# A change to a kernel

A Trainium2 kernel in raw Bass. Each change is traced through the code before it is run; then its result is given, and at the end why.

## The inputs

From the reference program:

~~~python
D_MODEL = 1024
BATCH = 1
SEQ = 512
DEPTH = 2
GLA_HEADS = 4
GLA_DK = D_MODEL // 2 // GLA_HEADS
GLA_DV = D_MODEL // GLA_HEADS
GLA_GATE_RANK = 16
GLA_TAU = 16.0
GLA_CHUNK = 64
SWA_HEADS = 16
SWA_KV_HEADS = 2
SWA_HD = 64
WINDOW = 128
SWA_BLOCK = 128
N_BUCKETS = 32
MAX_DISTANCE = 128
PEER_HEADS = 8
PEER_NKEYS = 128
PEER_NEXPERTS = PEER_NKEYS * PEER_NKEYS
PEER_QDIM = 256
PEER_TOPK = 16
PEER_TOKEN_BLOCK = 128
EPS = 1e-6
GLA_QK_W = GLA_HEADS * GLA_DK
GLA_V_W = GLA_HEADS * GLA_DV
SWA_Q_W = SWA_HEADS * SWA_HD
SWA_KV_W = SWA_KV_HEADS * SWA_HD
SPLIT_SIZES = (GLA_QK_W, GLA_QK_W, GLA_V_W, GLA_GATE_RANK, GLA_V_W, SWA_Q_W, SWA_KV_W, SWA_KV_W, D_MODEL, D_MODEL)
IN_W = GLA_QK_W * 2 + GLA_V_W * 2 + GLA_GATE_RANK + SWA_Q_W + SWA_KV_W * 2 + D_MODEL * 2
kernel_name = 'hybrid_gla_swa_peer_block'
_drawn_inputs = setup_inputs
def setup_inputs(seed: int = 0) -> dict:
    key = jax.random.key(seed)
    ks = jax.random.split(key, 21)
    f32 = jnp.float32
    nrm = lambda k, shape, s: jax.random.normal(k, shape, f32) * s
    L, D = DEPTH, D_MODEL
    return {
        'x': nrm(ks[0], (BATCH, SEQ, D), 1.0),
        'c': nrm(ks[1], (BATCH, D), 1.0),
        'w_ada': nrm(ks[2], (L, D, 6 * D), 0.5 * D ** -0.5),
        'b_ada': nrm(ks[3], (L, 6 * D), 0.02),
        'norm1_g': 1.0 + nrm(ks[4], (L, D), 0.02),
        'w_in': nrm(ks[5], (L, D, IN_W), D ** -0.5),
        'gla_gate_w2': nrm(ks[6], (L, GLA_GATE_RANK, GLA_QK_W), GLA_GATE_RANK ** -0.5),
        'gla_gate_b': nrm(ks[7], (L, GLA_QK_W), 0.1),
        'gla_norm_g': 1.0 + nrm(ks[8], (L, GLA_DV), 0.02),
        'swa_qnorm_g': 1.0 + nrm(ks[9], (L, SWA_HD), 0.02),
        'swa_knorm_g': 1.0 + nrm(ks[10], (L, SWA_HD), 0.02),
        'swa_sinks': nrm(ks[11], (L, SWA_HEADS), 0.5),
        'rel_bias': nrm(ks[12], (N_BUCKETS, SWA_HEADS), 0.2),
        'w_up_a': nrm(ks[13], (L, GLA_V_W, D), GLA_V_W ** -0.5),
        'w_up_b': nrm(ks[14], (L, SWA_Q_W, D), SWA_Q_W ** -0.5),
        'w_out': nrm(ks[15], (L, D, D), D ** -0.5),
        'norm2_g': 1.0 + nrm(ks[16], (L, D), 0.02),
        'peer_wq': nrm(ks[17], (L, D, PEER_HEADS * PEER_QDIM), D ** -0.5),
        'peer_subkeys': nrm(ks[18], (L, 2, PEER_NKEYS, PEER_QDIM // 2), (PEER_QDIM // 2) ** -0.5),
        'peer_u': nrm(ks[19], (L, PEER_NEXPERTS, D), D ** -0.5),
        'peer_v': nrm(ks[20], (L, PEER_NEXPERTS, D), 1.0),
    }
def setup_inputs(seed=0):
    import zlib
    import numpy as np
    out = dict(_drawn_inputs(seed))
    spreads = {}
    factors = {'gla_norm_g': 3.495, 'swa_qnorm_g': 7.51, 'swa_knorm_g': 6.515, 'swa_sinks': 53.692}
    for name, (base, spread) in spreads.items():
        noise = np.random.default_rng([zlib.crc32(name.encode()), seed]).standard_normal(out[name].shape)
        drawn = base * np.exp(spread * noise) if base else spread * noise
        out[name] = __import__('jax').numpy.asarray(drawn.astype(out[name].dtype))
    for name, factor in factors.items():
        out[name] = (out[name] * factor).astype(out[name].dtype)
    return out
~~~

## The kernel

This version passes the check below. Parts that the changes do not touch are left out, as marked.

~~~python
from contextlib import ExitStack
import numpy as np
import concourse.bass as bass
from concourse import mybir
ALU = mybir.AluOpType
ACT = mybir.ActivationFunctionType
F32 = mybir.dt.float32
F32R = mybir.dt.float32r
U32 = mybir.dt.uint32
AX_X = mybir.AxisListType.X
P = 128
DEPTH, SEQ, D = 2, 512, 1024
TT = SEQ // P
KC = D // P
GH, DK, DV, CHUNK = 4, 128, 256, 64
SH, HD = 16, 64
# ... lines 17 to 30 left out
BAND_BANKS = (0, 1, 4, 5, 6, 7)
# ... lines 32 to 41 left out
N_ADA1 = 2 * KC
N_ADA2 = N_ADA - N_ADA1
RAW = 4
ORDER_OF = []
for _l in range(DEPTH):
    _o = [("w", m) for m in range(U_MIXA + 4)]
    for _h in range(SH):
        _o += [("a", N_ADA1 + 2 * _h), ("a", N_ADA1 + 2 * _h + 1)] + ([("w", U_MIXA + 4 + _h)] if _h < 14 else [])
# ... lines 50 to 55 left out
START = [sum(len(o) for o in ORDER_OF[:_l]) for _l in range(DEPTH + 1)]
PLACE = [{u: START[_l] + p for p, u in enumerate(ORDER_OF[_l])} for _l in range(DEPTH)]
SLOT = [{u: p - NK * _l for u, p in PLACE[_l].items()} for _l in range(DEPTH)]
COLUMN_UNITS = ([(m, "act") for m in range(U_Q, U_V)] + [(m, "act") for m in range(U_SQ, U_MIXA)]
# ... lines 60 to 62 left out
DONE = {}
# ... lines 64 to 67 left out
C_IDENT, C_IOTA, C_SCAN, C_CAUSAL, C_HEADS, C_ONES, N_CONST = 0, 128, 256, 768, 896, 1024, 1152
C_TOKEN = C_HEADS + 64
V_N1, V_N2, V_BADA, V_GB, V_QN, V_KN, N_COLS = 0, 8, 16, 64, 68, 69, 70
def constants():
# ... lines 72 to 81 left out
    c[:, C_ONES:C_ONES + P] = 1.0
# ... lines 83 to 104 left out
class Chain:
    def __init__(self, eng, sem):
        self.eng, self.sem, self.n, self.off = eng, sem, 0, 0
# ... lines 108 to 114 left out
    def leave(self, count):
        assert self.n == self.per, self.n
        self.off, self.n = 0, self.saved + count * self.per
def trunk(nc, stream, x_in, c_in, cols_in, rows_in, w2_in, sub_in, rel_in, onehot_in, mask_in, const_in,
          out):
    band_d = nc.dram_tensor("band_bias", (SH, P * 384), F32, kind="Internal").ap()
# ... lines 121 to 128 left out
    raw = at("raw", 16, [P, RAW, 1024])
# ... lines 130 to 133 left out
    const = at("const", 80, [P, N_CONST])
    grow = at("grow", 84.5, [P, 2, D])
    cols = at("cols", 92.5, [P, DEPTH, N_COLS])
    rows = at("rows", 93.0625, [P, DV + SH])
# ... lines 138 to 141 left out
    ada_first = at("ada_first", Z + 32, [P, N_ADA1, 1024])
# ... lines 143 to 222 left out
    raw_more = at("raw_more", 48, [P, RING - RAW, 1024])
# ... lines 224 to 229 left out
    y0 = at("y0", Z + 84, [P, D])
    down = [at(f"down{b}", Z + 88 + 4 * b, [P, D]) for b in range(VB)]
    rel = at("rel", Z + 96, [P, SH])
    onehot = at("onehot", Z + 96.5, [P, 384])
    mask_s = at("mask_s", Z + 98, [P, 384])
    band = at("band", 48, [P, SH, 384])
    ident = const[:, C_IDENT:C_IDENT + P]
    iota = const[:, C_IOTA:C_IOTA + P]
    with ExitStack() as ctx:
        ps = ctx.enter_context(nc.psum_tensor("ps", [P, 8, 512], F32))
        def sem(name):
# ... lines 241 to 247 stand in the diff
        band_mm, band_out, band_stored, bias_free = sem("band_mm"), sem("band_out"), sem("band_stored"), sem("bias_free")
        bias_loaded = [sem(f"bias_loaded{b}") for b in range(4)]
        silu_ready, diag_ready, grow_mm = sem("silu_ready"), sem("diag_ready"), sem("grow_mm")
        sumsq, meansq, rstd, xn_ready, xT_mm, hf_ready, hhi_ready, h_ready = (
            sem("sumsq"), sem("meansq"), sem("rstd"), sem("xn_ready"), sem("xT_mm"), sem("hf_ready"),
            sem("hhi_ready"), sem("h_ready"))
        hf_act = sem("hf_act")
        x_ready, root_mm, spread_ready = sem("x_ready"), sem("root_mm"), sem("spread_ready")
        gate_mm, soft, decay, decay_exp, keys_ready, tail_mm, tail_ready = (
            sem("gate_mm"), sem("soft"), sem("decay"), sem("decay_exp"),
            sem("keys_ready"), sem("tail_mm"), sem("tail_ready"))
# ... lines 259 to 289 left out
        def ada_count(l, n):
            return N_ADA1 + l * N_ADA + (n - N_ADA1 if n >= N_ADA1 else N_ADA2 + n) + 1
        def down_raw(n):
            return raw[:, n % RING, :] if n % RING < RAW else raw_more[:, n % RING - RAW, :]
# ... lines 294 to 300 left out
        def _(sp):
            def load(place, b):
                sp.dma_start(raw[:, b, :], stream[bass.ds(place, 1)].rearrange("o p f -> p (o f)")
                             ).then_inc(raw_loaded[b], 16)
            def load_split(l, m, b):
                sp.wait_ge(lo_ready, m + (l * U_VE - RAW + 1))
                load(m + (PLACE[l]["w", 0 + U_U] - U_U + N_ADA1), b)
            def load_down(l, n):
                if n < RAW:
                    sp.wait_ge(lo_ready, (l + 1) * U_VE - RAW + n + 1)
# ... lines 311 to 314 left out
                sp.dma_start(down_raw(n), stream[N_ADA1 + PLACE[l]["w", U_VE] + n]).then_inc(down_loaded[n % RING], 16)
            def copy_down(l, n):
                unit = stream[N_ADA1 + PLACE[l]["w", U_VE] + n].rearrange("p (k c) -> p k c", k=2)
# ... lines 318 to 321 left out
            def load_listed(l, first, last):
                for p in range(first, last):
                    slot = SLOT[l][ORDER_OF[l][p]]
                    if p < RAW and l:
                        sp.wait_ge(down_lo, l * NK - RING + p + 1)
                    elif p >= RAW:
                        kind, k = ORDER_OF[l][p - RAW]
                        if kind == "w":
                            sp.wait_ge(lo_ready, l * U_VE + k + 1)
                        else:
                            sp.wait_ge(ada_used, ada_count(l, k))
                    load(N_ADA1 + START[l] + p, slot % RAW)
# ... lines 334 to 362 stand in the diff
                def load_bias(h):
                    sp.dma_start(bias_s[:, h % 4, :], band_d[h, P - 1:P - 1 + P * 383].rearrange(
                        "(q s) -> q s", s=383)[:, 0:256]).then_inc(bias_loaded[h % 4], 16)
                sp.wait_ge(bias_free, l * 13 + 1)
                sp.dma_start(silu_row[:], c_in).then_inc(c_loaded, 16)
                for h in range(4):
                    load_bias(h)
                at_head = swa + RAW
                for h in range(SH - 4):
                    load_listed(l, at_head, at_head + 3)
                    at_head += 3
                    sp.wait_ge(bias_free, l * 13 + h + 2)
                    load_bias(h + 4)
                queries = PLACE[l]["w", U_WQ + RAW] - START[l]
                load_listed(l, at_head, queries)
                sp.wait_ge(h_ready, (2 * l + 2) * KC)
                sp.dma_start(sub_raw[:], sub_in[l]).then_inc(sub_loaded, 16)
                load_listed(l, queries, queries + RAW)
                for n in range(queries, NK):
                    copy_down(l, n)
                with sp.Fori(U_WQ // RAW + 2, (U_U + 124) // RAW) as i:
                    for b in range(RAW):
                        load_split(l, i * RAW + b, b)
# ... lines 386 to 401 left out
                for n in range(125, NK):
                    load_split(l, U_U + n, n % RAW)
                for n in range(RAW):
# ... lines 405 to 407 left out
                for n in range(RAW, RING):
# ... lines 409 to 422 left out
        def _(act):
            step = Chain(act, act_step)
            def copy(o, i):
                return act.activation(o, i, ACT.Copy)
            def split_at(l, m, r, s, b):
                act.wait_ge(raw_loaded[b], (r + 1) * 16)
                act.wait_ge(unit_used, used(l, m) - 2)
                copy(w_hi[:, s, :], raw[:, b, :]).then_inc(hi_ready, 1)
            def split_next(l, m):
                slot = SLOT[l]["w", m]
                split_at(l, m, slot // RAW, m % 2, slot % RAW)
            def split_early(l, m):
                slot = SLOT[l]["w", m]
                act.wait_ge(raw_loaded[slot % RAW], (slot // RAW + 1) * 16)
                copy(w_hi[:, m, :], raw[:, slot % RAW, :]).then_inc(hi_ready, 1)
            def load_sqrt():
                act.activation(spare[:], const[:, C_ONES:C_ONES + 1], ACT.Sqrt)
            def split_down(l, n):
                act.wait_ge(down_loaded[n % RING], 16 * (l * (NK // RING) + n // RING + 1))
                act.wait_ge(unit_used, used(l, U_VE + n - SPLITS if n >= SPLITS else U_VE - 2 + min(n, 1)))
                copy(down_hi(n), down_raw(n)).then_inc(hi_ready, 1)
# ... lines 444 to 450 left out
            def after_unit(l, m):
                act.wait_ge(unit_used, used(l, m))
                split_next(l, m + 2)
# ... lines 454 to 459 left out
                elif m in (U_V + 3, U_V + 7):
                    dh = (m - U_V) // 4
                    copy(v_g[:, :, dh * 512:dh * 512 + 512], ps[:, 4:8, :]).then_inc(row_done, 1)
# ... lines 463 to 468 left out
                elif m == U_SV:
                    column_out(l, m, vT_s[:])
                elif m in range(U_MIXA, U_MIXB, 2):
                    c = (m - U_MIXA) // 2
                    if c >= 2:
                        act.wait_ge(col_dve, l * DVE_DONE + c - 1)
                    column_out(l, m, sig_a[:, c % 2, :], ACT.Sigmoid)
                elif m in range(U_MIXB, U_OUT, 2):
                    c = (m - U_MIXB) // 2
                    if c >= 2:
                        act.wait_ge(col_dve, l * DVE_DONE + 8 + c - 1)
# ... lines 480 to 485 stand in the diff
                        act.wait_ge(x_ready, (k - 1) * TT + tt + 1)
                    act.activation(ps[:, 2:4, :], x[:, tt, :].rearrange("p (a b) -> p a b", a=2), ACT.Square,
                                   accum_out=small[:, tt:tt + 1]
                                   ).then_inc(sumsq, 1)
                    act.wait_ge(sumsq, k * TT + tt + 1)
# ... lines 491 to 503 stand in the diff
                        act.wait_ge(h_ready, k * KC + c - 3)
                    act.activation(hf[:, c % 4, :], ps[:, 4 + c % 4, :], ACT.Identity,
                                   scale=mod[:, scale0 + c:scale0 + c + 1], bias=mod[:, shift0 + c:shift0 + c + 1]
                                   ).then_inc(hf_act, 1)
                def upper(c):
                    if c % 2:
                        act.wait_ge(hf_act, k * 4 + c // 2 + 1)
                    else:
                        act.wait_ge(hf_ready, k * 4 + c // 2 + 1)
                    copy(h_hi[:, c, :], hf[:, c % 4, :]).then_inc(hhi_ready, 1)
                for c in range(0, KC, 2):
                    upper(c)
                    if c == 0:
                        scaled(1)
                    upper(c + 1)
                    if c + 3 < KC:
                        scaled(c + 3)
            def transposed_hi(dst, count):
                for c in range(KC):
                    act.wait_ge(tr_mm, count + c + 1)
# ... lines 524 to 532 stand in the diff
                    after_unit(l, m)
                for h in range(GH):
                    k = l * GH + h
                    gb = cols[:, l, V_GB + h:V_GB + h + 1]
                    act.wait_ge(gate_mm, k + 1)
                    if h:
                        act.wait_ge(keys_ready, k)
                    step(act.activation(tmp[:, 0, :], ps[:, 2 + h % 2, :], ACT.Abs, bias=gb))
                    step(act.activation(tmp[:, 0, :], tmp[:, 0, :], ACT.Exp, scale=-1.0))
                    act.activation(tmp[:, 0, :], tmp[:, 0, :], ACT.Ln, bias=1.0).then_inc(soft, 1)
                    act.wait_ge(decay, k + 1)
                    act.activation(tmp[:, 2, :], tmp[:, 1, :], ACT.Exp, scale=1.0 / GLA_TAU)
# ... lines 545 to 553 left out
                    copy(ktail[:, h], ps[:, 0, :].rearrange("p (a b) -> p a b", a=TT)).then_inc(tail_ready, 1)
# ... lines 555 to 570 left out
                def keep_pT(h):
                    k = l * SH + h
# ... lines 573 to 575 left out
                    copy(pT[:, h % 2], ps[:, 6:8, :].rearrange("p a (b c) -> p (a b) c", b=4)).then_inc(pT_ready, 1)
                act.wait_ge(c_loaded, 16 * (l + 2))
                act.activation(silu_row[:], silu_row[:], ACT.Silu).then_inc(silu_ready, 1)
                for h in range(SH):
                    s, w = h % 2, 80 + 12 * (h % 4)
                    act.wait_ge(logit_ready, l * SH + h + 1)
# ... lines 582 to 592 left out
                keep_pT(SH - 1)
# ... lines 594 to 596 left out
                for c in range(KC):
                    act.wait_ge(mixed_sum, l * KC + c + 1)
                    copy(h_hi[:, c, :], mixedT[:, c, :]).then_inc(mixed_hi, 1)
# ... lines 600 to 603 left out
                norm(2 * l + 1)
                act.wait_ge(sub_loaded, 16 * (l + 1))
                copy(sub_hi[:], sub_raw[:]).then_inc(subhi_ready, 1)
                def keep_scores(n):
                    act.wait_ge(score_mm, l * 16 + n + 1)
                    copy(scores[:, :, n, :], ps[:, 2 + n % 2, :].rearrange("p (a b) -> p a b", a=TT)
                         ).then_inc(score_ready, 1)
                for m in range(U_WQ, U_U):
                    n = m - U_WQ
                    act.wait_ge(unit_used, used(l, m))
                    split_next(l, m + 2)
                    if n >= 2:
                        act.wait_ge(score_mm, l * 16 + n - 1)
                    copy(q_hi[:, n % 2, :], ps[:, ORDER[m] % 2, :]).then_inc(qhi_ready, 1)
# ... lines 618 to 620 left out
                def experts(i, n, first, extra=None):
                    for b in range(4):
                        mm = i * n + (U_U + first + b)
                        act.wait_ge(unit_used, used(l, mm))
                        if first + b + 2 < NK:
                            split_at(l, mm + 2, i * (n // RAW) + (SLOT[l]["w", U_U] + first + b + 2) // RAW, b % 2,
                                     (b + 2) % RAW)
                        else:
                            split_down(l, first + b + 2 - NK)
                        act.wait_ge(gel_stored[b % 2], i * (n * 8) + 16 * (l * NK + first + b - b % 2) // 2 + 16)
# ... lines 631 to 633 left out
                        act.wait_ge(col_act, i * n + (l * ACT_DONE + DONE[U_U][1] + first + b))
                        act.dma_start(act_units[bass.ds(i * n + (first + b), 1)].rearrange("o j t -> j (o t)"),
# ... lines 636 to 645 left out
                for tt in range(1, TT):
                    experts(0, 4, PICK0 + 4 * (tt - 1), gate_exp(tt))
                    act.wait_ge(pick_mm, l * DT + tt)
                    copy(idxT[:, tt, 0:2, :], ps[:, 4, 0:256].rearrange("p (a b) -> p a b", a=2))
                    copy(g_round[:, tt, :], ps[:, 4, 256:384]).then_inc(ghi_ready, 1)
                def keep_upper(n):
# ... lines 652 to 656 left out
                    copy(gatebuf[:, half, :, t:t + 4], both[:, 0:8:2, :].rearrange("p t i -> p i t")
# ... lines 658 to 673 left out
                def pair_hi(j):
                    act.wait_ge(w_prod, l * 64 + j + 1)
                    copy(g_hi[:, j // 4 % 2, j % 4 * 2:j % 4 * 2 + 2, :], a_in[:, j % 4]).then_inc(w_hi_ready, 1)
# ... lines 677 to 692 left out
        def _(pool):
# ... lines 694 to 708 left out
            for l in range(DEPTH):
                for m in range(U_U):
                    split(l * N_SPLIT + m, SLOT[l]["w", m] % RAW, m % 2)
                with pool.Fori(0, NK // RAW) as i:
                    for b in range(RAW):
                        split(i * RAW + (l * N_SPLIT + U_U + b), b)
# ... lines 715 to 727 left out
        def _(pe):
            def column_unit(m, bank, s, mov_hi, mov_lo, width=P, arriving=None, before=0):
                o = ps[0:width, bank, :]
                for c in range(KC):
                    if arriving:
                        pe.wait_ge(arriving, before + c + 1)
                    w = slice(c * P, c * P + width)
# ... lines 735 to 738 left out
            def row_unit(q, bank0, hi, lo, sta_hi, sta_lo, tiles=TT, opens=True, closes=True, by_tile=False):
# ... lines 740 to 742 left out
                for kk, tt in steps:
                    w = slice(kk * 512, kk * 512 + 512)
                    t = slice(tt * P, tt * P + P)
                    first, last = opens and q == 0 and kk == 0, closes and q == 3 and kk == 1
                    o = ps[:, bank0 + tt, :]
                    pe.matmul(o, sta_hi[:, 2 * q + kk, t], hi[:, w], start=first, stop=False)
                    pe.matmul(o, sta_hi[:, 2 * q + kk, t], lo[:, w], start=False, stop=False)
                    mm = pe.matmul(o, sta_lo[:, 2 * q + kk, t], hi[:, w], start=False, stop=last)
# ... lines 751 to 753 left out
            def column(l, m, mov_hi, mov_lo, width=P, arriving=None, before=0):
                pe.wait_ge(lo_ready, l * U_VE + m + 1)
                n = ORDER[m]
                if n >= 2:
                    eng, count = DONE[COLUMN_UNITS[n - 2][0]]
                    if eng == "act":
                        pe.wait_ge(col_act, l * ACT_DONE + count)
                    else:
                        pe.wait_ge(col_dve, l * DVE_DONE + count)
# ... lines 763 to 783 left out
            def norm(k):
                for c in range(KC):
                    if c == 0:
                        pe.wait_ge(xn_ready, (k + 1) * TT)
                    if c >= 4:
                        pe.wait_ge(hf_act if c % 2 else hf_ready, k * 4 + (c - 4) // 2 + 1)
                    for tt in range(TT):
                        mm = pe.transpose(ps[:, 4 + c % 4, tt * P:(tt + 1) * P], xn[:, tt, c * P:(c + 1) * P], ident)
                    mm.then_inc(xT_mm, 1)
            def transposed(src, count):
                for c in range(KC):
                    if c >= 4:
                        pe.wait_ge(tr_done, count + c - 3)
                    for tt in range(TT):
                        mm = pe.transpose(ps[:, 4 + c % 4, tt * P:(tt + 1) * P], src[:, tt, c * P:(c + 1) * P], ident)
                    mm.then_inc(tr_mm, 1)
            pe.sem_inc(unit_used, 2)
            pe.sem_inc(hot_used, HOT)
            pe.wait_ge(consts_loaded, 16 * 11)
# ... lines 803 to 811 stand in the diff
                    unit(l, m)
                pe.wait_ge(w2_loaded, (l + 1) * 16)
                pe.wait_ge(col_act, l * ACT_DONE + DONE[U_LR][1])
                def gate(h):
                    if h >= 2:
                        pe.wait_ge(decay, l * GH + h - 1)
                    pe.matmul(ps[:, 2 + h % 2, :], w2[:, h * P:(h + 1) * P], lrT[:], start=True, stop=True
                              ).then_inc(gate_mm, 1)
                gate(0)
                for h in range(GH):
                    k = l * GH + h
# ... lines 823 to 833 left out
                def updates(l, p, half):
# ... lines 835 to 837 left out
                    for h in (2 * half, 2 * half + 1):
                        for e in range(2 if p < TT - 1 else 1):
                            r = slice(64 * e, 64 * e + 64)
# ... lines 841 to 843 left out
                for p in range(TT):
# ... lines 845 to 858 left out
                    for t in range(max(4 * p - 4, 0), min(4 * p, 10)):
                        pe.wait_ge(sq_ready, l * 10 + t + 1)
                        r, w = 32 * (t % 4), C_HEADS + 18 - 2 * (t // 4)
                        pe.matmul(ps[r:r + 32, 7, :], const[:, w:w + 32], squares[t % 6][:], start=t < 4, stop=t >= 6,
# ... lines 863 to 888 left out
                def roots(first, last):
                    for n in range(first, last):
# ... lines 891 to 893 left out
                        r = slice(32 * (t % 4), 32 * (t % 4) + 32)
                        pe.matmul(ps[:, ROOT_BANKS[n % 6], :], spread[r, t // 4, :], inv_rms[r], start=True, stop=True).then_inc(root_mm, 1)
                def logits(h):
                    if h:
                        pe.wait_ge(logit_ready, l * SH + h)
                    r = slice(HD * (h % 2), HD * (h % 2) + HD)
# ... lines 900 to 908 left out
                def probs(h):
                    pe.wait_ge(prob_ready, l * SH + h + 1)
                    if h:
                        pe.wait_ge(pT_ready, l * SH + h)
# ... lines 913 to 916 left out
                def values(h):
                    pe.wait_ge(pT_ready, l * SH + h + 1)
                    if h:
                        pe.wait_ge(os_ready, l * SH + h)
                    kv = slice(h // 8 * HD, h // 8 * HD + HD)
# ... lines 922 to 935 left out
                for h in range(SH):
                    if h < SH - 1:
# ... lines 938 to 944 left out
                values(SH - 1)
                pe.wait_ge(os_ready, (l + 1) * SH)
                transposed(o_s, l * 2 * KC + KC)
                for m in range(U_MIXB + 1, U_OUT):
                    unit(l, m)
                    if m == U_MIXB + 1:
                        pe.wait_ge(diag_ready, l + 1)
                        for j in range(16):
                            mm = pe.matmul(ps[:, 4 + j // 4, j % 4 * P:j % 4 * P + P], const[:, C_ONES:C_ONES + P],
# ... lines 954 to 963 left out
                norm(2 * l + 1)
                def score(n):
# ... lines 966 to 970 left out
                    k = slice(n % 2 * P, n % 2 * P + P)
                    for tt in range(TT):
                        t = slice(tt * P, tt * P + P)
# ... lines 974 to 983 left out
                def experts(i, n, first, extra=None):
                    for b in range(4):
                        e = i * n + (first + b)
# ... lines 987 to 1025 left out
                        row_unit(u % 4, 2 + u // 4 * DT, down_hi(u), down_low(u), g_hi[:, s], g_lo[:, s], DT, opens, closes, closes and u == 7)
                sum_group(0, 0, opens=True)
                sum_group(1, 1)
                with pe.Fori(1, 7) as i:
                    sum_group(i * 2, 0)
                    sum_group(i * 2 + 1, 1)
                sum_group(14, 0)
                sum_group(15, 1, closes=True)
        @block.vector
        def _(dve):
            step = Chain(dve, dve_step)
            tt_op = dve.tensor_tensor
# ... lines 1038 to 1045 stand in the diff
                dve.wait_ge(rstd, k + 1)
# ... lines 1047 to 1054 stand in the diff
                        if c >= 4:
                            dve.wait_ge(h_ready, k * KC + c - 3)
                        dve.tensor_scalar(hf[:, c % 4, :], ps[:, 4 + c % 4, :], mod[:, scale0 + c:scale0 + c + 1],
                                          mod[:, shift0 + c:shift0 + c + 1], ALU.mult, ALU.add).then_inc(hf_ready, 1)
                    if c:
                        norm_lo(k, c - 2)
                        norm_lo(k, c - 1)
            def norm_lo(k, c):
                dve.wait_ge(hhi_ready, k * KC + c + 1)
                tt_op(h_lo[:, c, :], hf[:, c % 4, :], h_hi[:, c, :].bitcast(F32), ALU.subtract).then_inc(h_ready, 1)
            def transposed_lo(dst, hi, count):
                for c in range(KC):
                    dve.wait_ge(tr_hi, count + c + 1)
# ... lines 1068 to 1076 stand in the diff
            def streamed_modulation(l, n):
# ... lines 1078 to 1090 stand in the diff
                step(tt_op(mod[:, w], mod[:, w], cols[:, l, V_BADA + first:V_BADA + first + count], ALU.add))
                a, v = (8, V_N1) if first == 0 else (32, V_N2)
                step(dve.scalar_tensor_tensor(out=mod[:, a:a + 8], in0=mod[:, a:a + 8], scalar=1.0,
                                              in1=cols[:, l, v:v + 8], op0=ALU.add, op1=ALU.mult))
            def decay_of(l, h):
                k = l * GH + h
                dve.wait_ge(soft, k + 1)
                step(dve.tensor_scalar(tmp[:, 1, :], ps[:, 2 + h % 2, :], cols[:, l, V_GB + h:V_GB + h + 1], 0.0,
                                       ALU.add, ALU.min))
                step(tt_op(tmp[:, 2, :], tmp[:, 1, :], tmp[:, 0, :], ALU.subtract))
                step(dve.tensor_tensor_scan(tmp[:, 1, :], const[:, C_SCAN:C_SCAN + SEQ], tmp[:, 2, :], 0.0,
                                            ALU.mult, ALU.add))
                dve.tensor_scalar(small[:, 8 + h * 8:16 + h * 8], tmp[:, 1, CHUNK - 1:SEQ:CHUNK], 1.0 / GLA_TAU, None,
                                  ALU.mult).then_inc(decay, 1)
                dve.wait_ge(decay_exp, k + 1)
                dve.scalar_tensor_tensor(out=q_g[:, h, :], in0=q_g[:, h, :], scalar=DK ** -0.5, in1=tmp[:, 2, :],
                                         op0=ALU.mult, op1=ALU.mult)
                tt_op(kinv[:, h, :], k_g[:, h, :], tmp[:, 3, :], ALU.mult)
                tt_op(k_g[:, h, :], k_g[:, h, :], tmp[:, 4, :], ALU.mult).then_inc(keys_ready, 1)
                dve.wait_ge(keys_ready, k + 1)
            def gated_a(l, c):
                m = U_MIXA + 2 * c + 1
                dve.wait_ge(unit_used, used(l, m))
                dve.wait_ge(col_act, l * ACT_DONE + DONE[m - 1][1])
# ... lines 1115 to 1121 stand in the diff
                dve.wait_ge(row_done, l * 4 + 4)
                r16 = r_g[:].rearrange("p t (h v) -> p (t h) v", h=GH)
                step(tt_op(r16, r16, rows[:, 0:DV].unsqueeze(1).to_broadcast([P, 16, DV]), ALU.mult))
                step(dve.memset(attnT[:], 0.0))
                mask = const[:, C_CAUSAL:C_CAUSAL + P].bitcast(U32).unsqueeze(1).to_broadcast([P, GH, P])
                def update(p, half):
                    dve.wait_ge(upd_mm, l * 2 * TT + 2 * p + half + 1)
                    if p:
                        dve.wait_ge(o_mm, l * TT + p)
                    for e in range(2 if p < TT - 1 else 1):
                        c = 2 * p + e
                        for h in (2 * half, 2 * half + 1):
# ... lines 1134 to 1136 left out
                            else:
                                ins = dve.scalar_tensor_tensor(out=state_at(c + 1, h), in0=state_at(c, h),
                                                               scalar=small[:, 40 + h * 8 + c:41 + h * 8 + c], in1=u,
                                                               op0=ALU.mult, op1=ALU.add)
# ... lines 1141 to 1144 left out
                for p in range(TT):
# ... lines 1146 to 1153 left out
                    if p == TT - 1:
                        dve.wait_ge(sq_mm, (l + 1) * 10)
                        step(dve.tensor_scalar(inv_rms[:], ps[:, 7, :], EPS, None, ALU.add))
# ... lines 1157 to 1160 left out
                    step(dve.tensor_scalar(small[:, 76:80], small[:, 72:76], 1.0 / DV, EPS, ALU.mult, ALU.add))
# ... lines 1162 to 1169 left out
                for g in range(4):
                    r = slice(32 * g, 32 * g + 32)
                    ins = dve.tensor_copy(spread[r].rearrange("k r (a b) -> k (r a) b", b=HD),
                                          ident[r, 32 * g:32 * g + 6].unsqueeze(2).to_broadcast([32, 6, HD]))
# ... lines 1174 to 1179 left out
                def rooted(first, last):
                    for n in range(first, last):
# ... lines 1182 to 1188 left out
                def finish(h):
                    w = 80 + 12 * (h % 4)
                    den = small[:, w + 4:w + 8]
                    dve.wait_ge(prob_ready, l * SH + h + 1)
                    step(tt_op(den, den, small[:, w + 8:w + 12], ALU.add))
                    step(dve.reciprocal(den, den))
                    dve.wait_ge(os_mm, l * SH + h + 1)
                    tt_op(o_s[:, :, h * HD:(h + 1) * HD], ps[:, 3, 0:256].rearrange("p (a b) -> p a b", a=TT),
                          den.unsqueeze(2).to_broadcast([P, TT, HD]), ALU.mult).then_inc(os_ready, 1)
                for h in range(SH):
                    k, s = l * SH + h, h % 2
# ... lines 1200 to 1205 left out
                    tt_op(logit[:, s, 0, P:2 * P], lp[:, 0, P:2 * P], bias_s[:, h % 4, P:2 * P], ALU.add)
                    step(tt_op(logit[:, s, 1:4, :], lp[:, 1:4, :], bias_s[:, h % 4, :].unsqueeze(1).to_broadcast([P, 3, 256]),
                               ALU.add))
                    if h < SH - 4:
# ... lines 1210 to 1216 left out
                    streamed_modulation(l, N_ADA1 + 2 * h)
                    streamed_modulation(l, N_ADA1 + 2 * h + 1)
# ... lines 1219 to 1222 left out
                finish(SH - 2)
                finish(SH - 1)
                transposed_lo(ob_lo, ob_hi, l * 2 * KC + KC)
                modulation(l, N_ADA1, N_ADA2, ada_count(l, N_ADA - 1))
# ... lines 1227 to 1230 left out
                for c in range(KC):
# ... lines 1232 to 1238 left out
                    tt_op(mixedT[:, c, :], mixedT[:, c, :], part[:, c % 2, :], ALU.add).then_inc(mixed_sum, 1)
# ... lines 1240 to 1248 left out
                for m in range(U_OUT, U_WQ):
                    if (m - U_OUT) % 4 == 3:
                        dh = (m - U_OUT) // 4
                        w = slice(dh * 512, dh * 512 + 512)
                        if dh == 0:
                            dve.wait_ge(unit_used, used(l, m))
                            tt_op(xadd[:], ps[:, 4:8, :], grow[:, 0, w].unsqueeze(1).to_broadcast([P, TT, 512]),
                                  ALU.mult).then_inc(row_dve, 1)
                            dve.wait_ge(row_dve, l + 1)
                            step(tt_op(x[:, :, w], x[:, :, w], xadd[:], ALU.add))
                        else:
                            for tt in range(TT):
# ... lines 1261 to 1265 left out
                                tt_op(x[:, tt, w], x[:, tt, w], xadd[:, tt, :], ALU.add).then_inc(x_ready, 1)
                dve.wait_ge(x_ready, (2 * l + 1) * TT)
                norm(2 * l + 1)
                if l < DEPTH - 1:
                    modulation(l + 1, 0, N_ADA1, ada_count(l, N_ADA1 - 1))
                dve.wait_ge(subhi_ready, l + 1)
                tt_op(sub_lo[:], sub_raw[:], sub_hi[:].bitcast(F32), ALU.subtract).then_inc(sub_ready, 1)
                def top16(vals, rest_v, tops, idx, count):
                    for j in range(count):
                        ins = dve.max(tops(j)[:, 0:8], vals(j))
                    settle(ins)
                    for j in range(count):
                        ins = dve.match_replace(rest_v(j), tops(j)[:, 0:8], vals(j), LOWEST)
                    settle(ins)
                    for j in range(count):
# ... lines 1281 to 1283 left out
                    for j in range(count):
# ... lines 1285 to 1303 left out
                def experts_of(h):
                    for tt in range(TT):
                        ins = tt_op(cand[:, tt, :].rearrange("p (a b) -> p a b", a=TOPK),
                                    top[:, tt, 2 * h, :].unsqueeze(2).to_broadcast([P, TOPK, TOPK]),
                                    top[:, tt, 2 * h + 1, :].unsqueeze(1).to_broadcast([P, TOPK, TOPK]), ALU.add)
# ... lines 1309 to 1318 left out
                iota16 = const[:, C_IOTA:C_IOTA + TOPK].unsqueeze(1).to_broadcast([P, PICKS, TOPK])
                def pick_tile(tt):
# ... lines 1321 to 1324 left out
                    tt_op(best_t, best_t, gden_t[:, 8:16].unsqueeze(2).to_broadcast([P, PH, TOPK]), ALU.subtract
# ... lines 1326 to 1328 left out
                    for side in range(2):
# ... lines 1330 to 1335 left out
                        step(tt_op(match_t[:], iota16, half_ft[:].unsqueeze(2).to_broadcast([P, PICKS, TOPK]),
# ... lines 1337 to 1339 left out
                        step(tt_op(m4, m4, t4.unsqueeze(2).to_broadcast([P, PH, TOPK, TOPK]), ALU.mult))
                        if tt > 1 and side == 0:
                            dve.wait_ge(pick_mm, l * DT + tt - 1)
                        step(dve.tensor_reduce(picked_t[:, side, :], match_t[:], AX_X, ALU.add))
                    if tt == 0:
                        step(dve.scalar_tensor_tensor(out=e_id[:], in0=picked_t[:, 0, :], scalar=float(NK),
                                                      in1=picked_t[:, 1, :], op0=ALU.mult, op1=ALU.add))
                        dve.tensor_copy(e_row[:], e_id[:])
                        step(dve.tensor_scalar(e_act[:], e_id[:], float(SEQ), const[:, C_TOKEN:C_TOKEN + 1],
                                               ALU.mult, ALU.add))
# ... lines 1350 to 1353 left out
                    step(dve.tensor_reduce(gden_t[:, 0:8], best_t, AX_X, ALU.add))
                    step(dve.reciprocal(gden_t[:, 0:8], gden_t[:, 0:8]))
                    share = gden_t[:, 0:8].unsqueeze(2).to_broadcast([P, PH, TOPK])
# ... lines 1357 to 1368 left out
                iota4 = iota.unsqueeze(1).to_broadcast([P, 4, P])
                with dve.Fori(0, DT) as tt:
                    step.enter(tt, 1)
                    step(dve.tensor_copy(pick[:], idxT[:, bass.ds(tt + 1, 1)].rearrange("p o a b -> p (o a) b")))
                    def row(n, r):
                        return pick[:, r, 4 * n:4 * n + 4].unsqueeze(2).to_broadcast([P, 4, P])
# ... lines 1375 to 1378 left out
                    def weigh(n):
                        dve.wait_ge(same_ready, tt * 32 + (l * DT * 32 + n + 1))
                        tt_op(hot_i[:, n % HOT], same_i[:, n % 2].unsqueeze(2).to_broadcast([P, 4, 2, P]),
                              pick[:, 2:4, 4 * n:4 * n + 4].rearrange("p a t -> p t a").unsqueeze(3).to_broadcast([P, 4, 2, P]),
                              ALU.mult).then_inc(hot_ready, 1)
                    def add_lower(n):
# ... lines 1385 to 1388 left out
                        tt_op(g4, both[:, 1:8:2, :].rearrange("p t i -> p i t"), g4, ALU.add).then_inc(gate_ready, 1)
# ... lines 1390 to 1417 left out
                def add_row(k):
# ... lines 1419 to 1422 left out
                    else:
                        dve.wait_ge(row_added, l * PICKS + k - 1)
                        dve.scalar_tensor_tensor(out=o, in0=row, scalar=w, in1=o, op0=ALU.mult, op1=ALU.add
# ... lines 1426 to 1434 left out
                for n in range(NK):
# ... lines 1436 to 1439 left out
                    while rows_n < PICKS and row_unit_of(rows_n) <= n:
                        if rows_n % TOPK == 0:
                            h = slice(rows_n, rows_n + TOPK)
# ... lines 1443 to 1451 left out
                step(tt_op(y0[:], y0[:], even, ALU.add))
                step(tt_op(y0[:], y0[:], grow[:, 1, :], ALU.mult))
                dve.wait_ge(unit_used, used(l, U_VE + NK - 5))
                step(tt_op(ysum[:], ps[:, 2:5, :], grow[:, 1, 0:512].unsqueeze(1).to_broadcast([P, DT, 512]), ALU.mult))
                step(tt_op(x[:, 1:TT, 0:512], x[:, 1:TT, 0:512], ysum[:], ALU.add))
                tt_op(x[:, 0, :], x[:, 0, :], y0[:], ALU.add).then_inc(finished, 1)
                for tt in range(1, TT):
# ... lines 1459 to 1463 left out
                    tt_op(x[:, tt, 512:], x[:, tt, 512:], ysum[:, tt - 1, :], ALU.add).then_inc(finished, 1)
# ... lines 1465 to 1467 left out
_INS = ["stream", "x", "c", "cols", "rows", "w2", "sub", "rel", "onehot", "mask", "const"]
def lay_out(x, c, w_ada, b_ada, norm1_g, w_in, gla_gate_w2, gla_gate_b, gla_norm_g, swa_qnorm_g, swa_knorm_g,
# ... lines 1470 to 1479 left out
    stream = np.empty((N_ADA1 + START[DEPTH], P, 1024), f)
    cols = np.empty((P, DEPTH, N_COLS), f)
    ada_units = w_ada.reshape(DEPTH, D, N_ADA, P).transpose(0, 2, 3, 1)
    stream[0:N_ADA1] = ada_units[0, 0:N_ADA1]
    row = np.empty((DEPTH, P, DV + SH), f)
    at = np.cumsum([0, 512, 512, 1024, 16, 1024, 1024, 128, 128, 1024, 1024])
    for l in range(DEPTH):
# ... lines 1487 to 1494 left out
        for (kind, k), place in PLACE[l].items():
            if kind == "a":
                stream[N_ADA1 + place] = ada_units[l if k >= N_ADA1 else l + 1, k]
            elif k < U_U:
                stream[N_ADA1 + place] = split[k]
        o = N_ADA1 + PLACE[l]["w", U_U]
        stream[o:o + NK] = peer_u[l].reshape(NK, P, KC, P).transpose(0, 3, 2, 1).reshape(NK, P, 1024)
        stream[o + NK:o + 2 * NK] = peer_v[l].reshape(16, 4, 2, P, 2, 512).transpose(0, 4, 1, 3, 2, 5).reshape(
# ... lines 1503 to 1506 left out
    return {
        "stream": stream, "x": x.reshape(TT, P, D).transpose(1, 0, 2),
        "c": np.broadcast_to(c.reshape(1, D), (P, D)), "cols": cols, "rows": row,
        "w2": gla_gate_w2, "sub": peer_subkeys.transpose(0, 3, 1, 2).reshape(DEPTH, P, 256), "rel": rel_bias,
        "onehot": bucket_onehot(), "mask": band_mask(), "const": constants(),
# ... lines 1512 to 1526 left out
~~~

## The check

Each version is built for the chip and then run in the instruction-level simulator with its race detector on. The run must end, and the outputs must be finite and agree with the reference within bounds. A version can fail by a data race, a semaphore race, a deadlock, NaN or inf, wrong values, a read of memory that it has not written, or a refusal by the build. The simulator fills memory that was never written with NaN and refuses most reads of bytes that still belong to an earlier tile.

## Change 1, to the kernel above

~~~diff
--- before.py
+++ after.py
@@ -241,7 +241,7 @@
             return ctx.enter_context(nc.semaphore(name))
         raw_loaded = [sem(f"raw_loaded{b}") for b in range(RAW)]
         ada_used, hi_ready, lo_ready, unit_used = sem("ada_used"), sem("hi_ready"), sem("lo_ready"), sem("unit_used")
-        c_loaded, ada_first_loaded = sem("c_loaded"), [sem(f"ada_first_loaded{b}") for b in range(4)]
+        c_loaded, ada_first_loaded = sem("c_loaded"), [sem(f"ada_first_loaded{b}") for b in range(7)]
         col_act, col_dve, row_done = sem("col_act"), sem("col_dve"), sem("row_done")
         consts_loaded, x_loaded, params_loaded, small_free = (sem("consts_loaded"), sem("x_loaded"),
                                                               sem("params_loaded"), sem("small_free"))
@@ -334,29 +334,31 @@
                     if p >= RAW and 0 <= p - RAW < NK:
                         copy_down(l, p - RAW)
             sp.dma_start(silu_first[:], c_in).then_inc(c_loaded, 16)
-            for g in range(4):
-                r = slice(32 * g, 32 * g + 32)
-                sp.dma_start(rel[r], rel_in).then_inc(consts_loaded, 16)
-                sp.dma_start(onehot[r], onehot_in).then_inc(consts_loaded, 16)
+            sp.dma_start(const[:], const_in).then_inc(consts_loaded, 16)
             sp.dma_start(mask_s[:], mask_in).then_inc(consts_loaded, 16)
-            sp.dma_start(const[:], const_in).then_inc(consts_loaded, 16)
             sp.dma_start(cols[:], cols_in).then_inc(consts_loaded, 16)
             sp.dma_start(x[:], x_in).then_inc(x_loaded, 16)
-            for n in range(N_ADA1):
-                if n == 12:
-                    for h in range(SH):
-                        sp.wait_ge(band_out, h + 1)
-                        sp.dma_start(band_d[h].rearrange("(p c) -> p c", p=P), band[:, h, :]).then_inc(band_stored, 16)
-                sp.dma_start(ada_first[:, n, :], stream[n]).then_inc(ada_first_loaded[n // 4], 16)
+            def load_first(n, count):
+                sp.dma_start(ada_first[:, n:n + count, :], stream[n:n + count].rearrange("n p c -> p n c")
+                             ).then_inc(ada_first_loaded[n // 4 if n < 12 else n - 9], 16)
+            load_first(0, 4)
+            load_listed(0, 0, 2)
+            load_first(4, 4)
+            load_first(8, 4)
+            for n in range(12, N_ADA1):
+                load_first(n, 1)
             for half in range(2):
                 sp.sem_inc(gate_stored[half], 16)
             for l in range(DEPTH):
-                load_listed(l, 0, RAW)
+                load_listed(l, 0 if l else 2, RAW)
+                if l == 0:
+                    sp.wait_ge(band_out, SH)
+                    sp.dma_start(band_d.rearrange("h (p c) -> p h c", p=P), band[:]).then_inc(band_stored, 16)
                 if l:
                     sp.wait_ge(small_free, l)
                 sp.dma_start(rows[:], rows_in[l]).then_inc(params_loaded, 16)
                 if l == 0:
-                    sp.wait_ge(band_stored, 16 * SH)
+                    sp.wait_ge(band_stored, 16)
                 sp.dma_start(w2[:], w2_in[l]).then_inc(w2_loaded, 16)
                 swa = U_MIXA + 4
                 load_listed(l, RAW, swa + RAW)
@@ -480,6 +482,8 @@
                     column_out(l, m, sig[:, c % 4, :], ACT.Sigmoid)
             def norm(k):
                 if k == 0:
+                    split_next(0, 0)
+                    split_next(0, 1)
                     act.wait_ge(x_loaded, 16)
                 for tt in range(TT):
                     if k:
@@ -491,13 +495,10 @@
                 act.wait_ge(meansq, k + 1)
                 act.activation(small[:, 4:8], small[:, 4:8], ACT.Sqrt).then_inc(rstd, 1)
                 act.wait_ge(rstd, k + 1)
-                if k == 0:
-                    split_next(0, 0)
-                    split_next(0, 1)
                 act.activation(xn[:, 2, :], x[:, 2, :], ACT.Copy, scale=small[:, 6:7]).then_inc(xn_ready, 1)
                 scale0, shift0 = (8, 0) if k % 2 == 0 else (32, 24)
                 if k == 0:
-                    act.wait_ge(band_stored, 16 * SH)
+                    act.wait_ge(band_stored, 16)
                 def scaled(c):
                     act.wait_ge(xT_mm, k * KC + c + 1)
                     if c >= 4:
@@ -524,9 +525,16 @@
                     copy(dst[:, c, :], ps[:, 4 + c % 4, :]).then_inc(tr_hi, 1)
             act.sem_inc(gel_stored[0], 16)
             act.sem_inc(gel_stored[1], 16)
+            for g in range(4):
+                r = slice(32 * g, 32 * g + 32)
+                act.dma_start(rel[r], rel_in).then_inc(consts_loaded, 16)
+                act.dma_start(onehot[r], onehot_in).then_inc(consts_loaded, 16)
             act.wait_ge(consts_loaded, 16 * 11)
             act.wait_ge(c_loaded, 16)
             act.activation(silu_first[:], silu_first[:], ACT.Silu).then_inc(silu_ready, 1)
+            for h in range(SH):
+                act.wait_ge(band_mm, h + 1)
+                copy(band[:, h, :], ps[:, BAND_BANKS[h % len(BAND_BANKS)], 0:384]).then_inc(band_out, 1)
             for l in range(DEPTH):
                 norm(2 * l)
                 for m in range(U_R):
@@ -803,9 +811,9 @@
             for h in range(SH):
                 if h >= len(BAND_BANKS):
                     pe.wait_ge(band_out, h - len(BAND_BANKS) + 1)
-                r = slice(32 * (h % 4), 32 * (h % 4) + 32)
-                pe.matmul(ps[:, BAND_BANKS[h % len(BAND_BANKS)], 0:384], rel[r, h:h + 1].to_broadcast([32, P]), onehot[r],
-                          start=True, stop=True).then_inc(band_mm, 1)
+                g, o = 32 * (h % 4), ps[:, BAND_BANKS[h % len(BAND_BANKS)], 0:384]
+                pe.matmul(o, rel[g:g + 32, h:h + 1].to_broadcast([32, P]), onehot[g:g + 32], start=True, stop=False)
+                pe.matmul(o, const[g:g + 1, C_ONES:C_ONES + P], mask_s[g:g + 1], start=False, stop=True).then_inc(band_mm, 1)
             for l in range(DEPTH):
                 norm(2 * l)
                 for m in range(U_R):
@@ -1038,8 +1046,10 @@
             def settle(ins):
                 step(ins)
                 dve.sem_inc(fence, 1)
-            def norm(k, before_scale=None):
+            def norm(k):
                 scale0, shift0 = (8, 0) if k % 2 == 0 else (32, 24)
+                if k == 0:
+                    first_modulation(0, 12)
                 dve.wait_ge(sumsq, (k + 1) * TT)
                 step(dve.tensor_scalar(small[:, 4:8], small[:, 0:4], 1.0 / D, EPS, ALU.mult, ALU.add))
                 dve.reciprocal(small[:, 4:8], small[:, 4:8]).then_inc(meansq, 1)
@@ -1047,8 +1057,9 @@
                 for tt in (0, 1, 3):
                     dve.tensor_scalar(xn[:, tt, :], x[:, tt, :], small[:, 4 + tt:5 + tt], None, ALU.mult
                                       ).then_inc(xn_ready, 1)
-                if before_scale:
-                    before_scale()
+                if k == 0:
+                    first_modulation(12, N_ADA1)
+                    modulation(0, 0, N_ADA1, N_ADA1)
                 for c in range(0, KC + 2, 2):
                     if c < KC:
                         dve.wait_ge(xT_mm, k * KC + c + 1)
@@ -1068,9 +1079,6 @@
                     tt_op(dst[:, c, :], ps[:, 4 + c % 4, :], hi[:, c, :].bitcast(F32), ALU.subtract).then_inc(tr_done, 1)
             dve.sem_inc(gate_ready, 2)
             dve.wait_ge(consts_loaded, 16 * 11)
-            for h in range(SH):
-                dve.wait_ge(band_mm, h + 1)
-                tt_op(band[:, h, :], ps[:, BAND_BANKS[h % len(BAND_BANKS)], 0:384], mask_s[:], ALU.add).then_inc(band_out, 1)
             def modulation_unit(w, row, n):
                 dve.tensor_tensor_reduce(w, w, row[:], 1.0, 0.0, ALU.mult, ALU.add, accum_out=mod[:, n:n + 1]
                                          ).then_inc(ada_used, 1)
@@ -1078,13 +1086,11 @@
                 slot = SLOT[l]["a", n]
                 dve.wait_ge(raw_loaded[slot % RAW], 16 * (slot // RAW + 1))
                 modulation_unit(raw[:, slot % RAW, :], silu_row, n)
-            def first_modulation():
+            def first_modulation(first, last):
                 dve.wait_ge(silu_ready, 1)
-                for n in range(N_ADA1):
-                    if n % 4 == 0:
-                        dve.wait_ge(ada_first_loaded[n // 4], 64)
+                for n in range(first, last):
+                    dve.wait_ge(ada_first_loaded[n // 4 if n < 12 else n - 9], 16)
                     modulation_unit(ada_first[:, n, :], silu_first, n)
-                modulation(0, 0, N_ADA1, N_ADA1)
             def modulation(l, first, count, ready):
                 dve.wait_ge(ada_used, ready)
                 w = slice(first, first + count)
@@ -1115,7 +1121,7 @@
                 tt_op(mixedT[:, c, :], ps[:, ORDER[m] % 2, :], sig_a[:, c % 2, :], ALU.mult).then_inc(col_dve, 1)
             for l in range(DEPTH):
                 dve.tensor_scalar(cols[:, l, V_QN:V_QN + 1], cols[:, l, V_QN:V_QN + 1], HD ** -0.5, None, ALU.mult)
-                norm(2 * l, first_modulation if l == 0 else None)
+                norm(2 * l)
                 for h in range(GH):
                     decay_of(l, h)
                 dve.wait_ge(params_loaded, (l + 1) * 16)
~~~

### Trace

1. The diff in order.
   - `ada_first_loaded` grows from 4 semaphores to 7.
   - SP: the rel/onehot loads leave; `const` moves forward; `ada_first` loads become three 4-unit DMAs and four single ones; raw slots 0 and 1 load early; sixteen band stores become one; `band_stored` target is 16.
   - ACT `norm`: both first splits move ahead of `x_loaded`; the `band_stored` target changes.
   - ACT prologue: eight rel/onehot DMAs; sixteen band copies from PSUM.
   - PE: a second K=1 matmul per head adds the mask in banks 0,1,4..7.
   - DVE: the band adds leave; `first_modulation` takes a range and runs in two parts inside `norm(0)`.

2. Semaphore list. `n // 4 if n < 12 else n - 9` gives 0,1,2 for n=0..11, then 3,4,5,6 for n=12..15. Seven indices meet seven semaphores. Each gets one DMA of 16, and DVE waits for 16. For n=5, index 1 covers units 4..7, landed together. The load `ada_first[:, 4:8, :]` is [128,4,1024], matching `stream[4:8]` viewed as p n c. This closes.

3. `consts_loaded`. SP supplies const, mask, cols: 3. ACT supplies 4 times 2: 8. The total is 11, and every printed wait asks `16 * 11`. Could increments from two queues let a wait pass early? The target is the sum of every increment, so no partial set reaches it. ACT issues its eight DMAs before its own wait, so nothing is circular.

4. Early raw loads. `load_listed(0, 0, 2)` has p=0,1, below RAW with l=0, so neither wait branch applies. It fills slots 0 and 1, bytes 16..24 KiB. The later call `0 if l else 2` covers p=2,3 for layer 0 and 0..3 for layer 1, so each raw slot gets its first 16 once. Does dropping the earlier `band_out` wait expose an alias at 16..32 KiB? Band lies at 48..72 KiB, const starts at 80, and rel/onehot/mask sit from Z+96. The old raw loads were already unordered with the modulation and with xn, so `silu_first`, `ada_first` and xn could not share those bytes. No alias follows.

5. `ada_first` units 12..15, at Z+80..Z+96, now load without waiting for `band_out`. rel/onehot/mask start at Z+96 and band is at 48. The tenants `y0` and `down` are later users. No conflict.

6. Band matmuls. For h=0: g=0, bank 0; the first writes [128,384] with `start=True`, the second has stationary `const[0:1, 1024:1152]` [1,128], moving `mask_s[0:1]` [1,384], `start=False`. For h=7: g=96, bank 1, after `band_out` 2. For h=15: g=96, bank 5, after `band_out` 10, hence head 9, which used the same bank 15%6=3, 9%6=3. Correcting the bank: index 3 of the tuple is bank 5, and h=9 agrees. The width 384 fp32 is 1536 bytes, within a bank.

   Does the second product add? The Trainium skill's PSUM page says `first_mm` sets the bits for written columns and a following matmul without it accumulates where set. Both name the same columns and all four quadrants. Both operands begin at the same 32-aligned partition, so both use the same row tile; other heads in flight use other banks. The ones were written by `c[:, C_ONES:C_ONES + P] = 1.0`.

7. One mask row for all outputs. The old sum used mask row q for output partition q; now row g serves all 128. Is the mask the same on every row? `load_bias` reads element 127+383q+s, which is row q, column 127-q+s. A window or causal test depends on distance q+128-s, equal to 255 minus that column. Thus a column-only mask carries everything, as the column-only `onehot` does for the bias. `band_mask()` itself is left out, so this stays a small residual risk. The arithmetic is 1.0 times the mask plus bias in fp32.

8. ACT band copies. ACT waits `band_mm` h+1, reads bank `BAND_BANKS[h % 6]`, writes `band[:, h, :]`, increments `band_out`. PE's second matmul carries `band_mm`, so the sum is complete. SP waits `band_out` 16 and stores all heads with `h (p c) -> p h c`: the destination has partition step 384 and head step 49152, the same addresses as the sixteen old stores. One DMA gives 16, and both printed waits ask 16. Bias loads follow SP's own wait.

9. Band bytes reused. Writers into 48..72 KiB must follow the store. ACT still waits `band_stored` before `scaled` and `upper`, and `h_lo` follows through `hhi_ready`. DVE's even `hf` writes had no such wait before either. The moved splits write `w_hi`; earlier they too ran with no `band_stored` wait.

10. Moved splits. ACT waits raw_loaded[0] and [1] at 16, which SP supplies without waiting on anything. `unit_used` starts at 2 through `pe.sem_inc(unit_used, 2)`, and no unit had run at these splits in the passing order either, so the threshold is met. Could `w_hi` or Pool's lower half overwrite rel, onehot or mask? ACT has already passed `band_mm` 16, so PE has finished reading them.

11. What DVE loses. The removed block carried waits on `band_mm`. DVE now writes `mod` and `ada_first` while PE may still read rel/onehot/mask. `ada_first` ends at Z+96, where rel begins; `mod` is live through both layers, and its placement is on a line left out. `small[:, 4:8]` waits for `sumsq`, and xn for `rstd`, both from ACT after the band copies. PE's first transposes into bank 4 need `xn_ready` 4, including ACT's xn[2], behind the band reads. The banks are therefore protected.

12. DVE order and deadlock. `first_modulation(0, 12)` needs `silu_ready` and DMAs SP issues freely. Then `sumsq` from ACT, `meansq` back, `rstd`, xn; then units 12..15; `modulation` waits `ada_used` 16 = 12+4. ACT's `scaled(1)` comes after `upper(0)`, whose `hf_ready` follows modulation. SP's wait for `band_out` comes after the loads everyone needs. No circle forms. `norm` calls closures defined later in the body but before its first call.

13. Weighing. The riskiest new access is the mask matmul from a single row: its accumulation closes by `start=False` on the same bank, and its row choice by the diagonal read in `load_bias`. The left-out mask and `mod` placement are the remaining doubts. The forecast is that the version runs to the end with matching outputs.

Verdict before the run: it passes the check (chance of passing: 85 in 100).

### Result

The version passed the check. It also gave the right result on a Trainium2 chip.

## Why change 1 passed

A near version failed with a semaphore race:

~~~text
SemaphoreRace: DVE (I-21838) waits for semaphore $112 ada_first_loaded3 >= 16, which can be met by SP (I-179) (incremented it to 16) and also by SP (I-182) (incremented it to 64): on hardware the wait may pass after either.
~~~

From that version to this one:

~~~diff
--- before.py
+++ after.py
@@ -242,5 +242,5 @@
         raw_loaded = [sem(f"raw_loaded{b}") for b in range(RAW)]
         ada_used, hi_ready, lo_ready, unit_used = sem("ada_used"), sem("hi_ready"), sem("lo_ready"), sem("unit_used")
-        c_loaded, ada_first_loaded = sem("c_loaded"), [sem(f"ada_first_loaded{b}") for b in range(4)]
+        c_loaded, ada_first_loaded = sem("c_loaded"), [sem(f"ada_first_loaded{b}") for b in range(7)]
         col_act, col_dve, row_done = sem("col_act"), sem("col_dve"), sem("row_done")
         consts_loaded, x_loaded, params_loaded, small_free = (sem("consts_loaded"), sem("x_loaded"),
@@ -341,5 +341,5 @@
             def load_first(n, count):
                 sp.dma_start(ada_first[:, n:n + count, :], stream[n:n + count].rearrange("n p c -> p n c")
-                             ).then_inc(ada_first_loaded[n // 4], 16)
+                             ).then_inc(ada_first_loaded[n // 4 if n < 12 else n - 9], 16)
             load_first(0, 4)
             load_listed(0, 0, 2)
@@ -1090,5 +1090,5 @@
                 dve.wait_ge(silu_ready, 1)
                 for n in range(first, last):
-                    dve.wait_ge(ada_first_loaded[n // 4], 16 if n < 12 else 16 * (n - 11))
+                    dve.wait_ge(ada_first_loaded[n // 4 if n < 12 else n - 9], 16)
                     modulation_unit(ada_first[:, n, :], silu_first, n)
             def modulation(l, first, count, ready):
~~~

The easiest place to break was the completion count of the `ada_first` loads. Units 12 to 15 are now four separate DMAs, `load_first(n, 1)`, and DVE uses each unit as it lands.

In the near version all four increment `ada_first_loaded[n // 4]`, index 3, and DVE waits for `16 * (n - 11)`: 16, 32, 48, 64. The message says that the wait of DVE (I-21838) on `ada_first_loaded3 >= 16` can be met by SP (I-179) and also by SP (I-182). These are likely the loads of units 12 and 15, since the values named are 16 and 64. A count of 16 therefore does not show that unit 12 landed. The DMA page of the Trainium skill gives the same rule: completion is not FIFO per issuing engine, and it asks for one semaphore per in-flight slot.

The passing line `ada_first_loaded[n // 4 if n < 12 else n - 9]` stands in both the load and the wait, with `range(7)`. Indices 0, 1, 2 each serve one four-unit DMA, and 3, 4, 5, 6 one single-unit DMA, so each value of 16 has one source. `consts_loaded` is shared by 11 DMAs on two queues, but its printed waits ask for the full `16 * 11`.

The trace in hindsight. The forecast was right. Step 2 decided it: "Each gets one DMA of 16, and DVE waits for 16", though it did not say what a shared semaphore would do. Step 3 closed `consts_loaded` by the full sum. The numbers of step 8, 384, 49152 and 16, recount correctly. Steps 7 and 11 rested on left-out lines, `band_mask()` and the placement of `mod`; step 4 inferred the placement of `silu_first` and xn from the old order. The result settles the mask row, and the passing run found no race over `mod`; the chip run gave the right result.

To carry over. When a load is split into several DMAs whose consumer waits for each part, check that each part has its own semaphore, or that the wait asks for the full sum of all increments, or that each increment the wait does not count is ordered after the wait or after the increments it counts; otherwise partial counts on a shared semaphore do not name which transfer landed.
